# A change to a kernel

A Trainium2 kernel in raw Bass. Each change is traced through the code before it is run; then its result is given, and at the end why.

## The inputs

From the reference program:

~~~python
D_MODEL = 1024
BATCH = 1
SEQ = 512
DEPTH = 2
HEAD_DIM = 64
N_Q_HEADS = 12
N_KV_HEADS_A = 4
N_MEM_HEADS = 4
N_MEM = 256
MIX_WIDTH = (N_Q_HEADS + N_MEM_HEADS) * HEAD_DIM
W_IN_A = (N_Q_HEADS + 2 * N_KV_HEADS_A + N_MEM_HEADS) * HEAD_DIM
W_IN_B = (3 * N_Q_HEADS + N_MEM_HEADS) * HEAD_DIM
WINDOW = 128
BLOCK = 128
GRID_W = 64
NA_ROWS_MAX = 8
NA_COLS = 16
D_FF = -(-8 * D_MODEL // (3 * 256)) * 256
N_LAYERS_A = (DEPTH + 1) // 2
N_LAYERS_B = DEPTH // 2
EPS = 1e-6
NEG_INF = -1e30
N_META = 16
D_CONV = 512
CONV_A_WIDTH = 3
DN_HEADS = 4
DN_HEAD_DIM = 128
DN_DIM = DN_HEADS * DN_HEAD_DIM
DN_CONV_WIDTH = 4
DN_CHUNK = 64
D_MIX = D_CONV + DN_DIM
IN_DIM = 3 * D_CONV + 4 * DN_DIM + 2 * DN_HEADS
SWA_HEADS = 16
SWA_KV_HEADS = 4
SWA_HEAD_DIM = 64
SWA_WINDOW = 128
SWA_BLOCK = 128
D_FF_2 = 2816
FFN_CONV_WIDTH = 3
N_EVEN = (DEPTH + 1) // 2
N_ODD = DEPTH // 2
_drawn_inputs = setup_inputs
def setup_inputs(seed=0):
    out = dict(first_inputs(seed))
    for name, value in second_inputs(seed + 1).items():
        if name != "x":
            out[name + "_2"] = value
    return out
def setup_inputs(seed=0):
    import zlib
    import numpy as np
    out = dict(_drawn_inputs(seed))
    spreads = {}
    factors = {'norm_mix': 3.776,
     'norm_mem': 8.0,
     'sink_a': 78.351,
     'dn_norm_w_2': 3.446,
     'swa_q_norm_w_2': 8.0,
     'swa_k_norm_w_2': 8.0,
     'swa_sinks_2': 8.0}
    for name, (base, spread) in spreads.items():
        noise = np.random.default_rng([zlib.crc32(name.encode()), seed]).standard_normal(out[name].shape)
        drawn = base * np.exp(spread * noise) if base else spread * noise
        out[name] = __import__('jax').numpy.asarray(drawn.astype(out[name].dtype))
    for name, factor in factors.items():
        out[name] = (out[name] * factor).astype(out[name].dtype)
    return out
~~~

## The kernel

This version passes the check below. Parts that the changes do not touch are left out, as marked.

~~~python
import math
from contextlib import ExitStack, contextmanager
import concourse.bass as bass
from concourse import mybir
P = 128
D = 1024
DT = D // P
META = 16
SEQ = 512
TOK = META + SEQ
HALF = TOK // 2
MEM = 256
HD = 64
# ... lines 14 to 16 left out
UP, DOWN = DT, FF_J
EPS = 1e-6
NEG = -1e30
RING = 2
BANK = 512
KEY_STEP = P + META
# ... lines 23 to 25 left out
RPB_R, RPB_C, GRID = 15, 31, 64
# ... lines 27 to 31 left out
class Stage:
    def __init__(self, kind, slab0, pair0, tile0, tn0, ffn0, col0, h, blk=None, pre=None, post=None, to=None,
                 nf=None, nv=None, nt=None, blocks=None, bias=None, sink=None, qt=None, kt=None, group=None, y=None,
                 layer=None, conv=None, y2=None, what=None, n=None):
        self.kind, self.blk, self.layer = kind, blk, layer
        self.slab0, self.pair0 = slab0, pair0
        self.tile0, self.tn0, self.ffn0, self.col0 = tile0, tn0, ffn0, col0
        self.h, self.to, self.pre, self.post = h, to, pre, post
        self.nf, self.nv = nf, nv
        self.nt, self.blocks, self.bias, self.sink = nt, blocks, bias, sink
        self.qt, self.kt, self.group, self.y = qt, kt, group, y
        self.conv, self.y2, self.what, self.n = conv, y2, what, n
class Norm:
    def __init__(self, n, sq0, gain, blk, dual=False):
        self.n, self.sq0, self.gain, self.blk, self.dual = n, sq0, gain, blk, dual
def plan():
    out = []
    c = dict(slab=0, pair=0, tile=0, tn=0, ffn=0, col=0)
    kinds, norms = [], []
    side = [0]
    def slabs(n, size):
        kinds.extend([size] * n)
        c["slab"] += n
    def add(kind, **kw):
        kw.setdefault("h", side[0])
        out.append(Stage(kind, **{k + "0": v for k, v in c.items()}, **kw))
        return out[-1]
    def norm(gain, blk, dual=False):
# ... lines 60 to 62 left out
    def proj(nf, nv, blk):
        add("proj", nf=nf, nv=nv, blk=blk, pre=norms[-1])
        slabs(nf + nv, UP)
        c["col"] += 1
    def att(**kw):
        s = add("att", **kw)
        c["pair"] += kw["nt"] * len(kw["blocks"])
        c["tile"] += kw["nt"]
    def tail(gain, blk, layer, conv, following):
        up = norm(gain, blk)
        add("out", blk=blk, y2=conv and layer == 0, post=up, to=1 - side[0])
        slabs(DT, UP)
        side[0] = 1 - side[0]
        add("ffn", blk=blk, layer=layer, conv=conv, pre=up, post=following and norm(*following), to=side[0])
        for _ in range(FF_G):
# ... lines 78 to 81 left out
    add("memkv", pre=of_mem, post=norm(1, 1))
    slabs(8, UP)
    c["col"] += 1
    a_blocks = [dict(q=META + P * b, nq=P, keys=[(META + P * max(b - 1, 0), P * (min(b + 1, 3) - max(b - 1, 0) + 1))],
                     chunks=[(P * i, P, max(b - 1, 0) + i) for i in range(min(b + 1, 3) - max(b - 1, 0) + 1)],
                     bias=P if b == 0 else 0) for b in range(4)]
    n_blocks = [dict(q=META + P * b, nq=P, keys=[(META, SEQ)], chunks=[(P * i, P, i) for i in range(4)],
                     bias=(RPB_R // 2 - 1 - 2 * b) * GRID) for b in range(4)]
    m_blocks = [dict(q=META + P * b, nq=P, keys=[(0, MEM)], chunks=[(P * i, P, i) for i in range(2)], bias=0)
                for b in range(4)]
    s_blocks = [dict(q=0, nq=META, keys=[(P, META)], chunks=[(0, META, 4)], bias="meta"),
                dict(q=META, nq=P, keys=[(0, KEY_STEP)], chunks=[(0, P, 0), (P, META, 4)], bias="first")]
    for b in range(1, 4):
        s_blocks.append(dict(q=META + P * b, nq=P, keys=[(KEY_STEP * (b - 1), P + KEY_STEP)],
                             chunks=[(0, P, b - 1), (KEY_STEP, P, b), (P, META, 4)], bias="band"))
    proj(10, 2, 1)
    att(nt=6, blocks=a_blocks, bias="alibi", sink=0, qt=0, kt=6, group=3, y=0, layer=0)
    att(nt=2, blocks=m_blocks, bias=None, sink=None, qt=8, kt=0, group=1, y=6, layer=0)
    tail(2, 1, 0, False, (3, 1))
    proj(14, 6, 1)
    att(nt=6, blocks=n_blocks, bias="rpb", sink=None, qt=0, kt=6, group=1, y=0, layer=1)
    att(nt=2, blocks=m_blocks, bias=None, sink=None, qt=12, kt=0, group=1, y=6, layer=1)
    tail(4, 1, 1, False, (6, 2, True))
    add("even", pre=norms[-1])
    slabs(28, UP)
    c["col"] += 1
    add("tn", what="l2", n=8)
    c["tn"] += 8
    add("delta")
    add("tn", what="head", n=4)
# ... lines 112 to 118 stand in the diff
    return out, kinds
def delta_steps(n):
    levels = [s for s in range(1, LEVELS) if (1 << s) < n]
    pe = ["rows", "kk", "kq", "at"]
    dve = ["kc", "vc", "gb", "row", "dcol", "dlast", "dt", "dtm", "dl", "dlm", "a1", "a", "qk", "at",
           "x1", "x", "xt1", "xt"]
    pool = [("am", s) for s in levels]
    act = ["erow", "edec", "elast", "edt", "edl"]
    for s in levels:
# ... lines 128 to 134 left out
def build(nc, d):
# ... lines 136 to 140 left out
    with ctx:
        def sb(name, shape, dt=f32):
            return ctx.enter_context(nc.sbuf_tensor(name, shape, dt))
        def sem(name):
            return ctx.enter_context(nc.semaphore(name))
        x = sb("x", [P, DT, TOK])
        raw = sb("raw", [P, RING, DOWN * P])
        w_hi = sb("w_hi", [P, RING, DOWN * P], f32r)
        w_lo = sb("w_lo", [P, RING, DOWN * P], f32r)
        cst = sb("cst", [P, d["consts"].shape[1]])
        ident, ones, halves, tri = (cst[:, i * P:(i + 1) * P] for i in range(4))
# ... lines 152 to 163 left out
        dn_gain, q_gain, k_gain, eps_col = (vec[:, o + 60 + i:o + 61 + i] for i in range(4))
# ... lines 165 to 190 left out
        h_hi, h_lo, act_hi, act_lo, qk, val = [], [], [], [], [], []
# ... lines 192 to 215 left out
        sq = small("sq", [P, 2, TOK], f32, 4096)
# ... lines 217 to 220 left out
        root = small("root", [P, 2, TOK], f32, 4096 + 2 * TOK)
# ... lines 222 to 233 left out
        after_eq, before = (dn_cst[:, i * P:(i + 1) * P] for i in range(2))
# ... lines 235 to 243 left out
        ps = ctx.enter_context(nc.psum_tensor("ps", [P, 8 * BANK], f32))
        def bank(k):
            return ps[:, k * BANK:(k + 1) * BANK]
        def chunks(blk):
            return {0: [(0, 0, MEM)], 1: [(0, META, SEQ)], 2: [(0, 0, HALF), (BANK, HALF, HALF)]}[blk]
        def acc(s, blk):
            v = ps[:, s * 2 * BANK:(s + 1) * 2 * BANK]
            if blk == 2:
                return v.rearrange("p (c n) -> p c n", c=2)[:, :, 0:HALF]
            return v[:, 0:chunks(blk)[0][2]]
        def halves_of(t, blk):
            return t.rearrange("p (c n) -> p c n", c=2) if blk == 2 else t
        def span(blk):
            return slice(chunks(blk)[0][1], chunks(blk)[-1][1] + chunks(blk)[-1][2])
        def quad(k, n):
            return ps[:, k * BANK:k * BANK + DN_H * n].rearrange("p (h n) -> p h n", h=DN_H)
        def tn_segments(st):
            return {"l2": (qkv, [(0, 4, float(P) ** -0.5), (4, 4, 1.0)], 1.0),
                    "qk": (qk[st.h], [(0, 8, q_gain), (8, 2, k_gain)], 1.0 / HD),
                    "head": (qkv, [(8, 4, dn_gain)], 1.0 / P)}[st.what]
        mem_loaded, cst_loaded, loaded = sem("mem_loaded"), sem("cst_loaded"), sem("loaded")
        raw_full = [sem(f"raw_full{s}") for s in range(RING)]
        hi_done, lo_done, pe_done = sem("hi_done"), sem("lo_done"), sem("pe_done")
        acc_free = [sem(f"acc_free{s}") for s in range(RING)]
# ... lines 268 to 282 left out
        tn_sq, tn_ms, tn_rt, tn_r, tn_out = (sem(n) for n in ("tn_sq", "tn_ms", "tn_rt", "tn_r", "tn_out"))
# ... lines 284 to 289 left out
        COLS = {0: [(0, P), (P, P)], 1: [(META + P * b, P) for b in range(4)],
# ... lines 291 to 334 left out
        def _(sp):
# ... lines 336 to 399 left out
            for s in range(RING):
                sp.wait_ge(acc_free[s], n_slabs // 2)
# ... lines 402 to 404 left out
        def _(pool):
# ... lines 406 to 410 left out
            def stream(upto):
                nonlocal at
                upto = min(upto, n_slabs)
                while at < upto:
# ... lines 415 to 418 left out
                    with pool.Fori(0, (end - at) // 2) as i:
                        for s in range(RING):
                            split_lo(i + q0, s, size)
                    at = end
            def prepare(st):
                nb = len(st.blocks)
                t = slice(0, TOK) if st.bias == "band" else slice(META, TOK)
                def split(hi, lo, src, done):
                    nc.gpsimd.tensor_copy(hi, src).then_inc(hi_staged, 1)
                    pool.wait_ge(hi_staged, done)
                    return nc.gpsimd.tensor_tensor(lo, src, hi.bitcast(f32), ALU.subtract)
# ... lines 430 to 432 left out
                def stage_q(i):
                    read_before(i, s_done)
                    split(q_hi[:, i % 2, t], q_lo[:, i % 2, t], qk[st.h][:, st.qt + i, t], 2 * (i + st.tile0) + 1)
                def stage_k(i):
                    if st.bias == "band":
                        at = i // st.group + st.kt
                        keys = qk[st.h][:, at, META:TOK].rearrange("p (b n) -> p b n", n=P)
                        meta = qk[st.h][:, at, 0:META].unsqueeze(1).to_broadcast([P, 4, META])
                        hi, lo = (k[:, i % 2, :].rearrange("p (b n) -> p b n", n=KEY_STEP) for k in (k_hi, k_lo))
                        nc.gpsimd.tensor_copy(hi[:, :, P:KEY_STEP], meta)
                        nc.gpsimd.tensor_copy(hi[:, :, 0:P], keys).then_inc(hi_staged, 1)
                        pool.wait_ge(hi_staged, 2 * (i + st.tile0) + 2)
                        nc.gpsimd.tensor_tensor(lo[:, :, P:KEY_STEP], meta, hi[:, :, P:KEY_STEP].bitcast(f32),
                                                ALU.subtract)
                        nc.gpsimd.tensor_tensor(lo[:, :, 0:P], keys, hi[:, :, 0:P].bitcast(f32),
                                                ALU.subtract).then_inc(qk_staged, 1)
                        return
                    if st.bias is None:
                        src, kt = mk[:, st.layer, i, :], slice(0, MEM)
                    else:
                        src, kt = qk[st.h][:, i // st.group + st.kt, t], t
                    split(k_hi[:, i % 2, kt], k_lo[:, i % 2, kt], src, 2 * (i + st.tile0) + 2).then_inc(qk_staged, 1)
                def stage_v(i):
                    read_before(i, pv_done)
                    if st.bias is None:
# ... lines 458 to 460 left out
                    n = 2 if st.bias is None else 4
                    last = nc.gpsimd.tensor_copy(v_st[:, i % 2, 0:n, :], src)
                    if st.bias == "band":
# ... lines 464 to 466 left out
                def mask(i):
                    if st.bias != "rpb":
# ... lines 469 to 471 left out
                    for h in range(2):
                        nc.gpsimd.tensor_tensor(
                            bias_sb[:, i % 2, h, :].rearrange("p (r c) -> p r c", c=GRID), rpb_raw[:, h, :, ::-1],
                            grid_mask.unsqueeze(1).to_broadcast([P, RPB_R - 1, GRID]), ALU.add)\
                            .then_inc(rpb_masked, 1)
                return [stage_q, stage_k, stage_v, mask]
            def attend(st, nxt, nv):
                nb = len(st.blocks)
                def y_lo(i, b):
                    c = st.blocks[b]
                    q = slice(c["q"], c["q"] + c["nq"])
                    k = i * nb + (b + st.pair0)
                    pool.wait_ge(y_hi_ready, k + 1)
                    nc.gpsimd.tensor_tensor(h_lo[st.h][:, st.y + i, q], y_sb[:, (i * nb + b) % 2, 0:c["nq"]],
                                            h_hi[st.h][:, st.y + i, q].bitcast(f32), ALU.subtract)\
# ... lines 487 to 496 stand in the diff
                    for s in range(RING):
                        pool.wait_ge(acc_free[s], st.slab0 // 2)
                    chores[2](0)
                    stream(st.slab0 + 2)
                def tile(i, chores, tile0):
                    for b in range(nb):
                        if b < 4 and chores:
                            chores[b](tile0)
# ... lines 505 to 515 left out
            def gated_split(st):
                pool.wait_ge(ba_done, 1)
                for s in range(RING):
                    pool.wait_ge(acc_free[s], st.slab0 // 2)
                for m in range(4):
                    nc.gpsimd.tensor_copy(h_hi[st.h][:, m, :], conv_y[:, m, :]).then_inc(gated_hi, 1)
                    pool.wait_ge(gated_hi, m + 1)
                    nc.gpsimd.tensor_tensor(h_lo[st.h][:, m, :], conv_y[:, m, :], h_hi[st.h][:, m, :].bitcast(f32),
                                            ALU.subtract).then_inc(gated_lo, 1)
            def head_split(st):
                for j in range(4):
                    pool.wait_ge(head_hi, j + 1)
                    nc.gpsimd.tensor_tensor(h_lo[st.h][:, 4 + j, :], normed_o[:, j % 2, :],
                                            h_hi[st.h][:, 4 + j, :].bitcast(f32), ALU.subtract).then_inc(head_lo, 1)
# ... lines 530 to 543 left out
            for n, st in enumerate(stages):
                if st.kind == "tn" and st.what == "l2":
                    stream(st.slab0)
                    gated_split(st)
                    stream(st.slab0 + 2)
                if st.kind == "delta":
                    delta()
                if st.kind == "tn" and st.what == "head":
                    head_split(st)
                if st.kind == "proj":
                    stream(st.slab0 + st.nf + st.nv)
                if st.kind == "att":
                    nxt = stages[n + 1] if stages[n + 1].kind == "att" else None
                    before = next(t for t in reversed(stages[:n]) if t.kind in ("proj", "att"))
                    attend(st, nxt, before.nv)
            stream(n_slabs)
        @block.scalar
        def _(act):
            def split_hi(q, s, size=UP):
                if isinstance(q, int) and 2 * q + s >= n_slabs:
                    return
                act.wait_ge(raw_full[s], 16 * q + 16)
                if not (isinstance(q, int) and q == 0):
                    act.wait_ge(pe_done, 2 * q + s - 1)
                nc.scalar.activation(w_hi[:, s, 0:size * P], raw[:, s, 0:size * P], ACT.Copy).then_inc(hi_done, 1)
# ... lines 569 to 589 left out
            def split_ahead(q0, n, size=UP):
                with act.Fori(0, n) as i:
                    for s in range(RING):
                        split_hi(i + (q0 + 1), s, size)
            def split_and_round(q0, nm, to, size, last):
                for k in range(DT):
                    i, s = k // 2, k % 2
                    split_hi(q0 + 1 + i, s, size if i < DT // 2 - 1 else last)
                    act.wait_ge(acc_free[s], q0 + 1 + i)
                    round_tile(nm, x, h_hi[to], k)
                    square(nm, x, k)
            def root_mean(nm):
                act.wait_ge(ssq_done, nm.n + 1)
                if nm.dual:
# ... lines 604 to 606 left out
                    nc.scalar.activation(rstd_f[:, SEQ_T], rstd_f[:, SEQ_T], ACT.Exp, scale=-0.5).then_inc(f_root, 1)
# ... lines 608 to 611 left out
                    nc.scalar.activation(rstd[:, :], rstd[:, :], ACT.Exp, scale=-0.5).then_inc(f_rstd, 1)
                    return
                t = span(nm.blk)
                nc.scalar.activation(halves_of(rstd[:, t], nm.blk), acc(2, nm.blk), ACT.Ln, scale=1.0 / D,
                                     bias=eps_col).then_inc(ln_ready, 1)
                act.wait_ge(ln_ready, nm.n + 1)
                nc.scalar.activation(rstd[:, t], rstd[:, t], ACT.Exp, scale=-0.5).then_inc(rstd_ready, 1)
            def first_pair(st, table=None):
                q0 = st.slab0 // 2
                split_hi(q0 + 1, 0)
                root_mean(st.pre)
                if table:
                    act.preload_act_table_set(table)
                split_hi(q0 + 1, 1)
# ... lines 626 to 700 left out
            def ffn(st):
                g0 = st.ffn0 * FF_T
                t = span(st.blk)
                for g in range(FF_G):
                    q0 = (st.slab0 + g * (2 * FF_J + DT)) // 2
                    def body(j, ahead):
                        done = j + g0 + g * FF_J
                        split_hi(j + q0 + 1, 0, ahead)
                        if isinstance(j, int) and j == 0 and g == 0:
                            root_mean(st.pre)
# ... lines 711 to 713 left out
                        else:
                            act.wait_ge(acc_free[0], j + q0 + 1)
                        nc.scalar.activation(acc(2, st.blk), acc(2, st.blk), ACT.Silu).then_inc(silu_ready, 1)
                        split_hi(j + q0 + 1, 1, ahead)
                        act.wait_ge(acc_free[1], j + q0 + 1)
                        nc.scalar.activation(halves_of(act_hi[st.h][:, j, t], st.blk), acc(3, st.blk), ACT.Copy)\
# ... lines 720 to 726 left out
                    if g == FF_G - 1 and st.post:
                        split_and_round(q0 + FF_J, st.post, st.to, DOWN, UP)
                    else:
                        split_ahead(q0 + FF_J, DT // 2 - 1, DOWN)
                        for s in range(RING):
                            split_hi(q0 + FF_J + DT // 2, s)
            def even(st):
                q0 = st.slab0 // 2
                first_pair(st, SILU_SET)
                split_ahead(q0 + 1, 5)
                with act.Fori(0, 6) as i:
                    for s in range(RING):
                        split_hi(i + (q0 + 7), s)
                    for s in range(RING):
                        act.wait_ge(ev_conv, 2 * i + s + 1)
                        nc.scalar.activation(qkv[:, 2 * i + s, :], conv[:, s, :], ACT.Silu).then_inc(ev_silu, 1)
                with act.Fori(0, 2) as i:
                    for s in range(RING):
                        split_hi(i + (q0 + 13), s)
                    for s in range(RING):
                        act.wait_ge(acc_free[s], i + (q0 + 13))
                        nc.scalar.activation(zed[:, 2 * i + s, :], zed[:, 2 * i + s, :], ACT.Silu)
                act.preload_act_table_set(ROOT_SET)
                act.wait_ge(ba_dve, 4)
                nc.scalar.activation(dn_s[:, 1, :, :], ba[:, :, 0:DN_H], ACT.Exp, scale=-1.0).then_inc(ba_act, 1)
                nc.scalar.activation(dn_s[:, 3, :, :], dn_s[:, 2, :, :], ACT.Exp).then_inc(ba_act, 1)
# ... lines 753 to 758 stand in the diff
                for start, n, _ in segs:
                    def body(i):
                        for s in range(RING):
                            nc.scalar.activation(sq[:, s, :], buf[:, 2 * i + s + start, :], ACT.Square)\
                                .then_inc(tn_sq, 1)
                        for s in range(RING):
                            j = 2 * i + s + done
                            act.wait_ge(tn_ms, j + 1)
                            if not isinstance(j, int) or j >= 2:
                                act.wait_ge(tn_out, j - 1)
                            nc.scalar.activation(halves_of(root[:, s, :], 2), acc(2 + s, 2), ACT.Ln, scale=scale,
                                                 bias=eps_col).then_inc(tn_rt, 1)
                        for s in range(RING):
                            act.wait_ge(tn_rt, 2 * i + s + done + 1)
                            nc.scalar.activation(root[:, s, :], root[:, s, :], ACT.Exp, scale=-0.5).then_inc(tn_r, 1)
                        if st.what == "head":
                            for s in range(RING):
                                act.wait_ge(head_ready, 2 * i + s + 1)
                                nc.scalar.activation(h_hi[st.h][:, 4 + 2 * i + s, :], normed_o[:, s, :], ACT.Copy)\
# ... lines 778 to 786 stand in the diff
                    done += n
            def delta():
                def chunk(c, n):
                    levels = delta_steps(n)[0]
                    def need(which, name):
                        act.wait_ge((None, d_pe, d_dve, d_act, d_pool)[which], dn_at(which, c, name))
                    need(2, "dlast")
                    nc.scalar.activation(erow[:, :, 0:n], row[:, :, 0:n], ACT.Exp).then_inc(d_act, 1)
                    nc.scalar.activation(edec[0:n, :], dcol[0:n, :], ACT.Exp).then_inc(d_act, 1)
                    nc.scalar.activation(elast[0:n, :], dlast[0:n, :], ACT.Exp).then_inc(d_act, 1)
                    need(2, "dtm")
                    nc.scalar.activation(dt_[0:n, :, 0:n], dt_[0:n, :, 0:n], ACT.Exp).then_inc(d_act, 1)
                    need(2, "dlm")
                    nc.scalar.activation(dl_[0:n, :, 0:n], dl_[0:n, :, 0:n], ACT.Exp).then_inc(d_act, 1)
                    for s in levels:
                        need(1, ("z", s))
                        nc.scalar.activation(z_m[0:n, :, 0:n], quad(4, n)[0:n], ACT.Copy).then_inc(d_act, 1)
                    need(1, "vn")
                    nc.scalar.activation(v_new[0:n, :, :], quad(5, P)[0:n], ACT.Copy).then_inc(d_act, 1)
                chunk(0, META)
                with act.Fori(1, 5) as c:
                    chunk(c, P)
            for st in stages:
                if st.kind == "memkv":
# ... lines 811 to 817 stand in the diff
                    attend(st)
                elif st.kind == "ffn":
                    ffn(st)
                elif st.kind == "even":
                    even(st)
                elif st.kind == "tn":
                    tile_norm(st)
                elif st.kind == "delta":
                    delta()
        @block.tensor
        def _(pe):
            def begin(q, s):
                pe.wait_ge(lo_done, 2 * q + s + 1)
                if not isinstance(q, int) or q >= 1:
                    pe.wait_ge(acc_free[s], q)
            def slab(q, s, blk, hi, lo, nb=UP, made=None, at=0):
                begin(q, s)
                for k in range(nb):
                    if made is not None:
                        pe.wait_ge(made, at + k + 1)
                    wk = slice(k * P, (k + 1) * P)
                    for w, a in ((w_hi, hi), (w_hi, lo), (w_lo, hi)):
                        for po, to, n in chunks(blk):
                            last = nc.tensor.matmul(
                                ps[:, s * 2 * BANK + po:s * 2 * BANK + po + n], w[:, s, wk], a[:, k, to:to + n],
                                start=(k == 0 and w is w_hi and a is hi), stop=(k == nb - 1 and w is w_lo))
                last.then_inc(pe_done, 1)
            def slab_tokens(q, s, toks, hi, lo):
                begin(q, s)
                for j, (t0, n) in enumerate(toks):
                    out = ps[0:n, s * 2 * BANK + j * P:s * 2 * BANK + (j + 1) * P]
                    for k in range(DT):
                        wk = slice(k * P, (k + 1) * P)
                        for w, a in ((w_hi, hi), (w_hi, lo), (w_lo, hi)):
                            last = nc.tensor.matmul(out, a[:, k, t0:t0 + n], w[:, s, wk],
                                                    start=(k == 0 and w is w_hi and a is hi),
                                                    stop=(k == DT - 1 and w is w_lo))
                last.then_inc(pe_done, 1)
            def sum_squares(nm):
                pe.wait_ge(sq_added, nm.sq0 + DT * (1 + nm.dual))
                for po, to, n in chunks(nm.blk):
                    last = nc.tensor.matmul(ps[:, 4 * BANK + po:4 * BANK + po + n], ones,
                                            (sq_sum_f if nm.dual else sq_sum)[:, to:to + n], start=True, stop=True)
                if nm.dual:
                    last = nc.tensor.matmul(bank(6), ones, sq_sum[:, SEQ_T], start=True, stop=True)
                last.then_inc(ssq_done, 1)
            def turn_root(st):
                pe.wait_ge(rstd_ready, st.pre.n + 1)
                for j, (t0, n) in enumerate(COLS[st.pre.blk]):
# ... lines 867 to 869 left out
            def first_pair(st, blk, hi, lo, cols=True):
                q0 = st.slab0 // 2
                slab(q0, 0, blk, hi, lo, made=h_ready, at=DT * st.pre.n)
                sum_squares(st.pre)
                slab(q0, 1, blk, hi, lo)
                if cols:
                    turn_root(st)
            def many(q0, n, blk, hi, lo, **kw):
                with pe.Fori(0, n) as i:
                    for s in range(RING):
                        slab(i + q0, s, blk, hi, lo, **kw)
            def memkv(st):
                pe.wait_ge(cst_loaded, 16)
                for layer in range(2):
                    q = st.slab0 // 2 + 2 * layer
                    if layer == 0:
                        first_pair(st, 0, mem_hi, mem_lo)
                    for s in range(RING * (layer == 1)):
# ... lines 888 to 894 stand in the diff
                toks = [(META + P * b, P) for b in range(4)] + [(0, META)] * (st.blk == 2)
                q0 = (st.slab0 + st.nf) // 2
                if st.nv == 2:
                    for s in range(RING):
                        slab_tokens(q0, s, toks, hi, lo)
                else:
                    with pe.Fori(0, st.nv // 2) as i:
                        for s in range(RING):
                            slab_tokens(i + q0, s, toks, hi, lo)
            def attend(st):
# ... lines 905 to 919 left out
                def turn(p):
                    for h in range(2):
# ... lines 922 to 925 left out
                        for j, (col, n, _) in enumerate(p.c["chunks"]):
# ... lines 927 to 930 left out
                def values(p):
# ... lines 932 to 936 left out
                    cs = p.c["chunks"]
                    pe.wait_ge(pt_ready, 2 * p.count + 2)
                    for j, (_, n, vb) in enumerate(cs):
# ... lines 940 to 953 left out
                for s in range(RING):
                    pe.wait_ge(acc_free[s], st.slab0 // 2)
                if st.bias == "band":
# ... lines 957 to 965 left out
            def ffn(st):
                hi, lo, a_hi, a_lo = h_hi[st.h], h_lo[st.h], act_hi[st.h], act_lo[st.h]
                for g in range(FF_G):
                    q0 = (st.slab0 + g * (2 * FF_J + DT)) // 2
                    if g == 0:
                        first_pair(st, st.blk, hi, lo, cols=False)
                    many(q0 + (g == 0), FF_J - (g == 0), st.blk, hi, lo)
                    for s in range(RING):
                        slab(q0 + FF_J, s, st.blk, a_hi, a_lo, nb=DOWN, made=act_ready,
                             at=st.ffn0 * FF_T + g * FF_J)
                    many(q0 + FF_J + 1, DT // 2 - 1, st.blk, a_hi, a_lo, nb=DOWN)
            def even(st):
                hi, lo = h_hi[st.h], h_lo[st.h]
                first_pair(st, 2, hi, lo)
                many(st.slab0 // 2 + 1, 13, 2, hi, lo)
                pe.wait_ge(ba_dve, 2)
                for c in range(5):
                    n, t0 = (META, 0) if c == 0 else (P, META + P * (c - 1))
                    for k in range(DT):
                        for w, a in ((w_ba_hi, hi), (w_ba_hi, lo), (w_ba_lo, hi)):
                            last = nc.tensor.matmul(bank(4)[0:n, 8 * c:8 * c + 8], a[:, k, t0:t0 + n], w[:, k, :],
                                                    start=(k == 0 and w is w_ba_hi and a is hi),
                                                    stop=(k == DT - 1 and w is w_ba_lo))
                last.then_inc(ba_done, 1)
# ... lines 990 to 996 stand in the diff
                    with pe.Fori(0, n // 2) as i:
                        for s in range(RING):
# ... lines 999 to 1005 stand in the diff
                def chunk(c, n):
                    levels = delta_steps(n)[0]
                    t0 = 0 if isinstance(c, int) else P * c + (META - P)
                    def need(which, name):
                        pe.wait_ge((None, d_pe, d_dve, d_act, d_pool)[which], dn_at(which, c, name))
                    def heads(out, lhs, rhs, inc=True, start=True, stop=True):
                        for h in range(DN_H):
                            last = nc.tensor.matmul(out[:, h, :], lhs(h), rhs(h), start=start, stop=stop)
# ... lines 1014 to 1055 left out
            for st in stages:
# ... lines 1057 to 1062 left out
                elif st.kind == "out":
# ... lines 1064 to 1068 left out
                    many(st.slab0 // 2, DT // 2, st.blk, h_hi[st.h], h_lo[st.h])
# ... lines 1070 to 1078 left out
        def _(dve):
# ... lines 1080 to 1085 left out
            def loop(first, end):
                settle()
                with dve.Fori(first, end) as i:
                    yield i
                    settle()
            def wait(sem_, value):
                settle()
                dve.wait_ge(sem_, value)
            def stt(*a, **kw):
                settle()
                busy[0] = True
                return nc.vector.scalar_tensor_tensor(*a, **kw)
# ... lines 1098 to 1121 left out
            def ended(q, s):
                wait(pe_done, 2 * q + s + 1)
            def clear_sum(nm):
                if nm.n:
                    wait(ssq_done, nm.n)
                fill(sq_sum[:, span(1 if nm.dual else nm.blk)], 0.0)
# ... lines 1128 to 1130 left out
            def rest_of_tile(nm, src, hi, lo, k):
                wait(h_hi_ready, DT * nm.n + k + 1)
                g = gains[:, nm.gain, k:k + 1]
                if not nm.dual:
                    t = span(nm.blk)
                    stt(lo[:, k, t], src[:, k, t], g, hi[:, k, t].bitcast(f32), ALU.mult, ALU.subtract)\
                        .then_inc(h_ready, 1)
                    return
                stt(lo[:, k, META_T], src[:, k, META_T], g, hi[:, k, META_T].bitcast(f32), ALU.mult, ALU.subtract)
                stt(lo[:, k, SEQ_T], src[:, k, SEQ_T], gain_both[:, k:k + 1], hi[:, k, SEQ_T].bitcast(f32),
                    ALU.mult, ALU.subtract).then_inc(h_ready, 1)
            def add_square(nm, k):
                n, blk = nm.sq0 + k * (1 + nm.dual), 1 if nm.dual else nm.blk
                sums = halves_of(sq_sum[:, span(blk)], blk)
                wait(sq_ready, n + 1)
                tt(sums, sums, acc(2 + n % 2, blk), ALU.add).then_inc(sq_added, 1)
                if nm.dual:
                    wait(sq_ready, n + 2)
                    tt(sq_sum_f[:, META_T], sq_sum_f[:, META_T], bank(7)[:, 0:META], ALU.add)
                    tt(sq_sum_f[:, SEQ_T], sq_sum_f[:, SEQ_T], acc(3, 1), ALU.add).then_inc(sq_added, 1)
            def scaled(out, src, nm):
                return tt(out, src, halves_of(rstd[:, span(nm.blk)], nm.blk), ALU.mult)
            def root_cols(st):
                wait(col_done, st.col0 + 1)
                copy(rstd_col[:, 0:2 if st.pre.blk == 0 else 4],
                     col_bank[:, 0:2 if st.pre.blk == 0 else 4, 0])
                if st.pre.blk == 2:
                    copy(rstd_col[0:META, 4:5], col_bank[0:META, 4, 0:1])
            def memkv(st):
                wait(mem_loaded, 16 * N_FIRST)
                tt(gain_both[:, :], gains[:, 5, :], gains[:, 6, :], ALU.mult)
                clear_sum(st.pre)
                for k in range(DT):
                    rest_of_tile(st.pre, mem_in, mem_hi, mem_lo, k)
                for k in range(DT):
                    add_square(st.pre, k)
                wait(rstd_ready, st.pre.n + 1)
                for k in range(DT):
                    layer, s = k // 4, k % 2
                    ended(st.slab0 // 2 + k // 2, s)
                    if k % 4 < 2:
                        scaled(mk[:, layer, s, :], acc(s, 0), st.pre).then_inc(acc_free[s], 1)
                    else:
                        if k == 2:
                            root_cols(st)
                        tt(mv[:, layer, :, s * P:(s + 1) * P], acc(s, 0).rearrange("p (b n) -> p b n", b=2),
                           rstd_col[:, 0:2].unsqueeze(2).to_broadcast([P, 2, P]), ALU.mult).then_inc(acc_free[s], 1)
                    if k == 0:
                        clear_sum(st.post)
                        wait(loaded, 16 * N_LOADS)
                    rest_of_tile(st.post, x, h_hi[st.h], h_lo[st.h], k)
                    add_square(st.post, k)
# ... lines 1183 to 1193 stand in the diff
                    ended(i + q1, s)
                    last = tt(
                        val[st.h][:, 0:4, bass.ds((2 * i + s) * P, P)],
                        bank(2 * s).rearrange("p (b n) -> p b n", b=4),
                        rstd_col[:, 0:4].unsqueeze(2).to_broadcast([P, 4, P]), ALU.mult)
                    if st.blk == 2:
                        last = tt(val[st.h][0:META, 4, bass.ds((2 * i + s) * P, P)], bank(2 * s + 1)[0:META, 0:P],
# ... lines 1201 to 1208 stand in the diff
                            v_tile(i, s)
            def attend(st):
                scale = HD ** -0.5
                def bias(p):
                    c = p.c
                    if st.bias in ("alibi", "rpb"):
                        return bias_sb[:, p.tile_slot, :, c["bias"]:c["bias"] + p.n]
                    m = {"meta": meta_mask, "first": first_mask, "band": band_mask}[c["bias"]]
                    return m.unsqueeze(1).to_broadcast([p.nq, 2, p.n])
                def scores(p):
                    if p.b == 0 and st.bias == "alibi":
                        wait(alibi_full, 16 * p.tile + 16)
                    if p.b == 0 and st.bias == "rpb":
# ... lines 1222 to 1229 left out
                    src = ps[0:p.nq, 2 * p.slot * BANK:2 * (p.slot + 1) * BANK]\
                        .rearrange("p (h n) -> p h n", h=2)[:, :, 0:p.n]
                    if st.bias is None:
                        ts(out, src, scale, None, ALU.mult).then_inc(s_read, 1)
                    else:
                        stt(out, src, scale, bias(p), ALU.mult, ALU.add).then_inc(s_read, 1)
# ... lines 1236 to 1253 left out
                over_pairs(loop, st, step)
# ... lines 1255 to 1258 left out
            def residual(q0, blk, nm, to):
                def add(m, i, s):
                    ended(i + q0, s)
                    xm = halves_of(x[:, m, span(blk)], blk)
                    tt(xm, xm, acc(s, blk), ALU.add).then_inc(acc_free[s], 1)
                if nm is None:
                    with loop(0, DT // 2) as i:
                        for s in range(RING):
                            add(2 * i + s, i, s)
                    return
                clear_sum(nm)
                for m in range(DT):
                    add(m, m // 2, m % 2)
                    rest_of_tile(nm, x, h_hi[to], h_lo[to], m)
                    add_square(nm, m)
            def ffn(st):
                t = span(st.blk)
                turned, prod_ps = acc(2, st.blk), acc(3, st.blk)
                if st.conv:
                    fill(padded[:, 0, 0:3], 0.0)
                wait(rstd_ready, st.pre.n + 1)
                for g in range(FF_G):
                    q0 = (st.slab0 + g * (2 * FF_J + DT)) // 2
                    def body(j):
                        done = j + st.ffn0 * FF_T + g * FF_J
                        ended(j + q0, 0)
                        if st.conv:
# ... lines 1286 to 1288 left out
                            scaled(shifted(2), acc(0, 2), st.pre).then_inc(acc_free[0], 1)
                            ts(turned, shifted(2), w[2], None, ALU.mult)
                            stt(turned, shifted(1), w[1], turned, ALU.mult, ALU.add)
                            stt(turned, shifted(0), w[0], turned, ALU.mult, ALU.add).then_inc(gate_ready, 1)
                        else:
                            scaled(turned, acc(0, st.blk), st.pre).then_inc(acc_free[0], 1)
# ... lines 1295 to 1297 left out
                        tt(prod_ps, halves_of(gated[:, t], st.blk), acc(1, st.blk), ALU.mult)\
                            .then_inc(acc_free[1], 1)
                        wait(act_hi_ready, done + 1)
                        tt(halves_of(act_lo[st.h][:, j, t], st.blk), prod_ps,
                           halves_of(act_hi[st.h][:, j, t].bitcast(f32), st.blk), ALU.subtract).then_inc(act_ready, 1)
# ... lines 1303 to 1318 left out
            def even(st):
# ... lines 1320 to 1333 left out
                with loop(0, 4) as i:
                    ended(i + q0, 0)
                    tt(halves_of(prod[:, :], 2), acc(0, 2), halves_of(rstd_sq[:, :], 2), ALU.mult)\
                        .then_inc(acc_free[0], 1)
                    wait(acc_free[0], i + q0 + 1)
                    ended(i + q0, 1)
                    tt(halves_of(padded[:, 0, 3:3 + TOK], 2), halves_of(prod[:, :], 2), acc(1, 2),
                                            ALU.mult).then_inc(acc_free[1], 1)
                    wait(acc_free[1], i + q0 + 1)
# ... lines 1343 to 1345 left out
                with loop(0, 2) as i:
                    for s in range(RING):
                        ended(i + (q0 + 4), s)
                        v = halves_of(conv_y[:, 2 * i + s, :], 2)
                        tt(v, v, acc(s, 2), ALU.mult).then_inc(acc_free[s], 1)
                def conv_tile(i):
                    for s in range(RING):
                        ended(i + (q0 + 6), s)
                        scaled(halves_of(padded[:, s, 3:3 + TOK], 2), acc(s, 2), st.pre)\
                            .then_inc(acc_free[s], 1)
                        wait(acc_free[s], i + (q0 + 7))
# ... lines 1357 to 1361 left out
                for j in range(4):
                    ended(q0 + 12 + j // 2, j % 2)
                    scaled(halves_of(zed[:, j, :], 2), acc(j % 2, 2), st.pre).then_inc(acc_free[j % 2], 1)
# ... lines 1365 to 1375 left out
                tt(dn_s[:, 0, :, :], ba[:, :, DN_H:8],
                                        dt_bias.unsqueeze(1).to_broadcast([P, 5, DN_H]), ALU.add).then_inc(head_step, 1)
# ... lines 1378 to 1381 left out
                stt(dn_s[:, 3, :, :], dn_s[:, 0, :, :], 0.0, dn_s[:, 3, :, :], ALU.max,
                                               ALU.add).then_inc(head_step, 1)
                ts(dn_s[:, 1, :, :], dn_s[:, 1, :, :], 1.0, None, ALU.add).then_inc(head_step, 1)
# ... lines 1385 to 1390 left out
            def tile_norm(st):
                buf, segs, _ = tn_segments(st)
                done = st.tn0
                for start, n, gain in segs:
                    def body(i):
                        for s in range(RING):
                            j = 2 * i + s + done
                            wait(tn_r, j + 1)
                            tile = buf[:, 2 * i + s + start, :]
                            if st.what != "head":
                                stt(tile, tile, gain, root[:, s, :], ALU.mult, ALU.mult)\
                                    .then_inc(tn_out, 1)
# ... lines 1403 to 1405 left out
                            stt(normed_o[:, s, :], tile, gain, root[:, s, :], ALU.mult, ALU.mult)\
                                .then_inc(tn_out, 1)
# ... lines 1408 to 1415 left out
            def delta():
                def chunk(c, n):
# ... lines 1418 to 1442 left out
                    tt(dt_[sq4], dt_[sq4], all_heads(after_eq), ALU.add).then_inc(d_dve, 1)
                    tt(dl_[sq4], per_token(dcol[0:n, :], n), row[sq4], ALU.subtract).then_inc(d_dve, 1)
                    need(2, "dl")
                    tt(dl_[sq4], dl_[sq4], all_heads(before), ALU.add).then_inc(d_dve, 1)
# ... lines 1447 to 1481 left out
                    tt(state[:, :, :], state[:, :, :], quad(4, P), ALU.add).then_inc(d_dve, 1)
                    copy(qkv[:, 8:12, tok], quad(6, n)).then_inc(d_dve, 1)
                wait(tn_out, 8)
# ... lines 1485 to 1546 left out
        both = np.stack([gate, val], 1).reshape(FF_G, 2 * FF_J, P, DT * P)
# ... lines 1548 to 1556 left out
        both, dn = ffn_slabs(up, down)
# ... lines 1558 to 1600 left out
~~~

## The check

Each version is built for the chip and then run in the instruction-level simulator with its race detector on. The run must end, and the outputs must be finite and agree with the reference within bounds. A version can fail by a data race, a semaphore race, a deadlock, NaN or inf, wrong values, a read of memory that it has not written, or a refusal by the build. The simulator fills memory that was never written with NaN and refuses most reads of bytes that still belong to an earlier tile.

## Change 1, to the kernel above

~~~diff
--- before.py
+++ after.py
@@ -112,7 +112,7 @@
     c["tn"] += 4
     tail(7, 2, 0, True, (8, 2))
     proj(10, 2, 2)
-    add("tn", what="qk", n=10)
+    out[-1].what = "qk"
     c["tn"] += 10
     att(nt=8, blocks=s_blocks, bias="band", sink=1, qt=0, kt=8, group=4, y=0, layer=3)
     tail(9, 2, 1, True, None)
@@ -487,10 +487,11 @@
                         .then_inc(y_lo_ready, 1)
                 chores = prepare(st)
                 if nv:
-                    for s in range(RING):
-                        pool.wait_ge(acc_free[s], (st.slab0 - nv) // 2)
                     if st.bias == "band":
                         pool.wait_ge(tn_out, st.tn0)
+                    else:
+                        for s in range(RING):
+                            pool.wait_ge(acc_free[s], (st.slab0 - nv) // 2)
                     chores[0](0)
                     chores[1](0)
                     chores[3](0)
@@ -753,6 +754,26 @@
                 nc.scalar.activation(ea[:, :], a_log, ACT.Exp).then_inc(ba_act, 1)
                 act.wait_ge(ba_act, 2)
                 nc.scalar.activation(dn_s[:, 3, :, :], dn_s[:, 3, :, :], ACT.Ln, bias=1.0).then_inc(ba_act, 1)
+            def heads_norm(st):
+                _, _, scale = tn_segments(st)
+                q0 = st.slab0 // 2
+                def pair(i):
+                    j = 2 * i + st.tn0
+                    for s in range(RING):
+                        act.wait_ge(acc_free[s], i + q0 + 1)
+                        nc.scalar.activation(sq[:, s, :], qk[st.h][:, 2 * i + s, :], ACT.Square).then_inc(tn_sq, 1)
+                    split_hi(i + (q0 + 2), 0)
+                    for s in range(RING):
+                        act.wait_ge(tn_ms, j + s + 1)
+                        act.wait_ge(tn_out, j + s - 1)
+                        nc.scalar.activation(halves_of(root[:, s, :], 2), acc(2 + s, 2), ACT.Ln, scale=scale,
+                                             bias=eps_col).then_inc(tn_rt, 1)
+                    for s in range(RING):
+                        act.wait_ge(tn_rt, j + s + 1)
+                        nc.scalar.activation(root[:, s, :], root[:, s, :], ACT.Exp, scale=-0.5).then_inc(tn_r, 1)
+                    split_hi(i + (q0 + 2), 1)
+                for i in range(st.nf // 2):
+                    pair(i)
             def tile_norm(st):
                 buf, segs, scale = tn_segments(st)
                 done = st.tn0
@@ -778,9 +799,6 @@
                                     .then_inc(head_hi, 1)
                     if st.what == "l2":
                         act.wait_ge(ev_silu, 12)
-                    if st.what == "qk":
-                        for s in range(RING):
-                            act.wait_ge(acc_free[s], st.slab0 // 2)
                     if st.what == "head":
                         act.wait_ge(d_dve, dn_prev(2, 5))
                     peeled(act.Fori, n // 2, body)
@@ -811,7 +829,10 @@
                     memkv(st)
                 elif st.kind == "proj":
                     first_pair(st)
-                    split_ahead(st.slab0 // 2 + 1, (st.nf + st.nv) // 2 - 1)
+                    if st.what == "qk":
+                        heads_norm(st)
+                    else:
+                        split_ahead(st.slab0 // 2 + 1, (st.nf + st.nv) // 2 - 1)
                 elif st.kind == "out":
                     split_and_round(st.slab0 // 2, st.post, st.to, UP, UP)
                 elif st.kind == "att":
@@ -888,7 +909,29 @@
                         slab(q, s, 0, mem_hi, mem_lo)
                     for s in range(RING):
                         slab_tokens(q + 1, s, [(0, P), (P, P)], mem_hi, mem_lo)
+            def mean_squares(st, i):
+                for s in range(RING):
+                    pe.wait_ge(tn_sq, st.tn0 + 2 * i + s + 1)
+                    for po, to, m in chunks(2):
+                        last = nc.tensor.matmul(ps[:, (4 + 2 * s) * BANK + po:(4 + 2 * s) * BANK + po + m],
+                                                halves, sq[:, s, to:to + m], start=True, stop=True)
+                    last.then_inc(tn_ms, 1)
+            def proj_heads(st):
+                hi, lo = h_hi[st.h], h_lo[st.h]
+                first_pair(st, st.blk, hi, lo)
+                q0, n = st.slab0 // 2, st.nf // 2
+                toks = COLS[2]
+                for i in range(1, n):
+                    slab(q0 + i, 0, st.blk, hi, lo)
+                    mean_squares(st, i - 1)
+                    slab(q0 + i, 1, st.blk, hi, lo)
+                slab_tokens(q0 + n, 0, toks, hi, lo)
+                mean_squares(st, n - 1)
+                slab_tokens(q0 + n, 1, toks, hi, lo)
             def proj(st):
+                if st.what == "qk":
+                    proj_heads(st)
+                    return
                 hi, lo = h_hi[st.h], h_lo[st.h]
                 first_pair(st, st.blk, hi, lo)
                 many(st.slab0 // 2 + 1, st.nf // 2 - 1, st.blk, hi, lo)
@@ -990,7 +1033,6 @@
             def tile_norm(st):
                 buf, segs, _ = tn_segments(st)
                 done = st.tn0
-                matrix = halves if st.what == "qk" else ones
                 if st.what == "l2":
                     pe.wait_ge(ba_dve, 4)
                 for _, n, _ in segs:
@@ -999,7 +1041,7 @@
                             pe.wait_ge(tn_sq, 2 * i + s + done + 1)
                             for po, to, m in chunks(2):
                                 last = nc.tensor.matmul(ps[:, (4 + 2 * s) * BANK + po:(4 + 2 * s) * BANK + po + m],
-                                                        matrix, sq[:, s, to:to + m], start=True, stop=True)
+                                                        ones, sq[:, s, to:to + m], start=True, stop=True)
                             last.then_inc(tn_ms, 1)
                     done += n
             def delta():
@@ -1183,11 +1225,26 @@
             def proj(st):
                 q0 = st.slab0 // 2
                 wait(rstd_ready, st.pre.n + 1)
-                with loop(0, st.nf // 2) as i:
+                def f_tile(i, s):
+                    ended(i + q0, s)
+                    scaled(halves_of(qk[st.h][:, 2 * i + s, span(st.blk)], st.blk), acc(s, st.blk), st.pre)\
+                        .then_inc(acc_free[s], 1)
+                def norm_pair(i):
                     for s in range(RING):
-                        ended(i + q0, s)
-                        scaled(halves_of(qk[st.h][:, 2 * i + s, span(st.blk)], st.blk), acc(s, st.blk), st.pre)\
-                            .then_inc(acc_free[s], 1)
+                        j = 2 * i + s
+                        tile, g = qk[st.h][:, j, :], next(g for a, n, g in tn_segments(st)[1] if a <= j < a + n)
+                        wait(tn_r, st.tn0 + j + 1)
+                        stt(tile, tile, g, root[:, s, :], ALU.mult, ALU.mult).then_inc(tn_out, 1)
+                if st.what == "qk":
+                    for i in range(st.nf // 2):
+                        f_tile(i, 0)
+                        if i:
+                            norm_pair(i - 1)
+                        f_tile(i, 1)
+                else:
+                    with loop(0, st.nf // 2) as i:
+                        for s in range(RING):
+                            f_tile(i, s)
                 q1 = q0 + st.nf // 2
                 root_cols(st)
                 def v_tile(i, s):
@@ -1201,8 +1258,10 @@
                                   rstd_col[0:META, 4:5].to_broadcast([META, P]), ALU.mult)
                     last.then_inc(acc_free[s], 1)
                 if st.nv == 2:
-                    for s in range(RING):
-                        v_tile(0, s)
+                    v_tile(0, 0)
+                    if st.what == "qk":
+                        norm_pair(st.nf // 2 - 1)
+                    v_tile(0, 1)
                 else:
                     with loop(0, st.nv // 2) as i:
                         for s in range(RING):
~~~

### Trace

1. The hunks.
- plan: the "qk" tn stage goes; the last proj gets `what="qk"`. tn0 stays 12 (8 l2, 4 head).
- Pool `attend`: the band case keeps only `tn_out >= 22`.
- ACT `heads_norm`: Square into `sq`, Ln from banks 4-7 into `root`, Exp, `split_hi` interleaved.
- ACT `tile_norm`: drops the qk `acc_free` waits; dispatch calls `heads_norm`.
- PE `mean_squares` (banks 4-7), `proj_heads`; `tile_norm` always uses `ones`.
- DVE `proj`: `f_tile`, `norm_pair` interleaved; `root_cols` keeps its place in the text.

2. Slab counts. nf=10, nv=2, q0=slab0/2; pairs q0..q0+4 are f tiles, q0+5 is values. ACT `first_pair` splits q0+1; `pair(i)` splits q0+2..q0+6. The old `split_ahead(q0+1, 5)` split `i + (q0+1) + 1` = q0+2..q0+6. Same set. `toks = COLS[2]` replaces an explicit list; the entry for 2 is left out (line 291), though `root_cols` puts META at index 4, like the old list.

3. Deadlock? `split_hi(q,s)` waits `pe_done >= 2q+s-1`, the end of slab (q-1,s). Trip i=0:
- ACT Square s=0,1 waits `acc_free[s] >= q0+1`, from DVE `f_tile(0,s)`, which wait for slabs (q0,s).
- `split_hi(q0+2,0)` needs slab (q0+1,0), whose weights `first_pair` split. PE runs it, then `mean_squares(0)` with `tn_sq >= 13, 14`, already given.
- ACT Ln waits `tn_ms >= 13,14`, `tn_out >= 11,12` (head stage). Exp gives `tn_r` 13,14.
- `split_hi(q0+2,1)` needs slab (q0+1,1), which PE issues next; its `begin` needs `acc_free[1] >= q0+1`, met.
- DVE: `f_tile(1,0)`, `norm_pair(0)`, `f_tile(1,1)`; all inputs exist.
Last trip i=4: ACT Squares need `f_tile(4,1)`; `split_hi(q0+6,0)` needs `slab_tokens(q0+5,0)`, whose weights `pair(3)` split. `mean_squares(4)` follows, Ln waits `tn_out >= 19,20` from `norm_pair(3)`, DVE runs `v_tile(0,0)`, `norm_pair(4)`, `v_tile(0,1)`. `split_hi(q0+6,1)` also waits on `raw_full`; the SP refill lines are left out and unchanged. No cycle appears in the printed waits.

4. `sq` reuse. Square of pair i overwrites `sq[:, s]` read by `mean_squares(i-1)`. ACT waited `tn_ms >= j+s+1` in pair i-1 for both slots before its Ln, and `tn_ms` rides on the last matmul. The wait orders it.

5. Banks 4-7, PE write against Ln read. `mean_squares(i)` waits `tn_sq` of pair i. That Square comes on ACT after `act.wait_ge(tn_rt, j+s+1)` of pair i-1, and `tn_rt` is incremented by the Ln itself. Ln(i-1) is therefore complete for both slots.

6. Banks 4-5 hold the pre-norm sum of squares too: `root_mean` reads `acc(2, blk)`, then `act.wait_ge(ln_ready, ...)` precedes everything in `heads_norm`. Earlier DVE `add_square` reads of banks 4-7 end before `sq_added`, which PE waited on in `sum_squares`. Both close on those waits.

7. `root` reuse. Ln of pair i slot s waits `tn_out >= 12+2i+s-1`, that is the count after tile 2(i-1)+s (number 12+2i-2+s+1). Exact match. `qk` tile: `norm_pair` overwrites it after `tn_r`, which follows Square through `tn_sq`, `tn_ms`, `tn_rt`. Gains: j 0-7 take `q_gain`, 8-9 `k_gain`, as in `tn_segments`. Scale 1/HD with `halves`, as before.

8. `col_bank`. PE `first_pair` ends with `turn_root`, which writes the transposed `rstd` columns and increments `col_done`; DVE `root_cols` reads `col_bank[:, 0:4, 0]` after all ten f tiles. The definition of `col_bank` and the body of `turn_root` are left out (lines 291-334, 867-869). What the printed lines fix: `turn_root` is issued after `slab(q0,1)` and before slab (q0+1,0), and the columns survive in the passing code through four more pairs. With blk 2 the slabs write `s*2*BANK + {0, BANK}`, banks 0-3, only the first matmul of each group with `start=True`. `col_bank` is a PE output, so PSUM, and likely lies in banks 4-7. In the passing code nothing touched banks 4-7 between `turn_root` and `root_cols`.

9. After the change. PE order: `turn_root`, slab (q0+1,0), `mean_squares(0)` writes banks 4,5 (s=0) and 6,7 (s=1), columns 0..263 of each, all 128 partitions. So does every later `mean_squares`. DVE `root_cols` runs only after `f_tile(4,1)`, which waits for slab (q0+4,1), issued after `mean_squares(3)`; matmuls complete in program order by the Trainium skill's TensorE page. So `mean_squares(0..3)` certainly land between the write and the read of `col_bank`. If its five columns sit in the first 264 columns of the bank, as a view from the bank start with five entries would at least for entry 0, they are overwritten with sums of squares of q/k.

10. Is that overwrite a race or ordered? `mean_squares(0..3)` come before the read through `pe_done`: ordered, only wrong data. `mean_squares(4)` waits `tn_sq >= 21,22`, which follow `acc_free[s] >= q0+5` from `f_tile(4,s)`. `root_cols` is issued on DVE after `f_tile(4,1)` and increments nothing. PE before it: `slab_tokens(q0+5,0)` waits `acc_free[0] >= q0+5`, from `f_tile(4,0)`, again before `root_cols`. No semaphore links the `root_cols` copies to `mean_squares(4)` in either direction. The PE write to banks 4-7 and the DVE read of `col_bank` are unordered. ACT Ln of pair 3 reads those banks as well, ordered before DVE `norm_pair(3)`, so that pair closes; Ln of pair 4 against `root_cols` is likewise unordered. The Trainium skill's PSUM page counts any two engines on one bank and quadrant as a collision, even at disjoint columns, so the finding holds wherever in banks 4-7 `col_bank` lies.

11. An earlier instance? `turn_root` waits `rstd_ready`; `mean_squares(0)` follows on the same engine. Ln of pair 0 reads banks after `tn_ms`. Nothing unordered there.

12. Pool. `tn_out >= 22` covers all ten normed `qk` tiles for `stage_q` and `stage_k`; `acc_free >= slab0//2` still guards `stage_v`. Pool streams the proj's slabs before `attend`, so the wait on `tn_out` blocks no needed `split_lo`; `split_hi(q0+6, s)` on ACT needs none. The attention stage on PE waits `acc_free[s] >= slab0//2`; `acc_free[1]` comes from `v_tile(0,1)`, after `norm_pair(4)` and so after the last Ln. Its further waits are left out. Whether `sq` and `root` alias other live buffers is set in lines left out; their offsets are unchanged.

13. Table sets: Square, Ln and Exp ran together in the old qk stage, and Copy (`split_hi`) beside `root_mean` in `first_pair`; no new operand type or engine appears, so no build refusal is foreseen.

14. Weighing. No deadlock and no miscounted wait. The fault is the lifetime of `col_bank`: `mean_squares` now writes banks 4-7 while the columns wait to be read. The ordered overwrites give wrong `rstd_col` and wrong values, seen only at the final comparison; the sums are finite and positive. The unordered pair `mean_squares(4)` against `root_cols` exists on every schedule and would be met by the race detector during the run, earlier. The uncertainty is the exact placement of `col_bank`. Forecast: a data race on PSUM, with wrong values second.

Verdict before the run: it fails with a data race (chance of passing: 8 in 100).

### Result

The version failed with a data race.

~~~text
PsumBankConflict: PSUM bank conflict (core 0): PE WRITE(ps) and the earlier DVE READ(ps) both use PSUM bank 7, partitions 0-31, and nothing orders them: the earlier instruction is DVE instruction #1229 and engine PE is only synchronized with DVE instructions through #1227.
Prior Instruction I-16556 : DVE TensorCopy out=[dt.float32@rstd_col_set+4:[[8, 16], [1, 1]]] in=[dt.float32@ps_set+3916:[[4096, 16], [1, 1]]] 
Current Instruction I-11507 :  PE Matmult out=[dt.float32@ps_set+3584:[[4096, 128], [1, 264]]] in=[dt.float32@sq_80_set+792:[[1056, 128], [1, 264]], dt.float32@cst_set+256:[[1008, 128], [1, 128]]] start_tensor_calc=True stop_tensor_calc=True tile_size=(128, 128) tile_position=(0, 0)  update:S[tn_ms]++1
~~~

## Trying a fix

Step 10 found it: `mean_squares(4)` is the PE write at ps 3584, slot 1 in bank 7; the second `root_cols` copy is DVE #1229, reading 3916. PE knows DVE only through #1227. The columns must be read before `f_tile(0, 1)` releases the first bank 7 write.

~~~diff
--- before.py
+++ after.py
@@ -1237,4 +1237,5 @@
                         stt(tile, tile, g, root[:, s, :], ALU.mult, ALU.mult).then_inc(tn_out, 1)
                 if st.what == "qk":
+                    root_cols(st)
                     for i in range(st.nf // 2):
                         f_tile(i, 0)
@@ -1246,6 +1247,6 @@
                         for s in range(RING):
                             f_tile(i, s)
+                    root_cols(st)
                 q1 = q0 + st.nf // 2
-                root_cols(st)
                 def v_tile(i, s):
                     ended(i + q1, s)
~~~

Both copies now precede `f_tile(0, 0)` on DVE, so `acc_free`, then `tn_sq`, order them before every `mean_squares` write and every Ln of `heads_norm`. `turn_root` follows slab (q0, 1), which needs no `acc_free` from this stage, so the `col_done` wait should close no cycle. No count changes. The risks left are unprinted aliases of `sq`, `root` or `rstd_col`, and a later fault that the race hid. Chance of passing: 84 in 100.

The patched version passed the check.

The run confirms that reading the columns earlier ends the conflict and that the `col_done` wait closes no cycle; the patched version was not run on a chip. The patch cures the fault but orders more than bank 7 needs: `f_tile(0, 0)` now waits through `root_cols` for slab (q0, 1) and `turn_root`. Reading before `f_tile(0, 1)` would do for bank 7. The "must" before the patch is too strong for entry 4: a read of it between `norm_pair(3)` and `f_tile(4, 1)` would also be ordered, after `mean_squares(3)` through `tn_r` and before the bank 7 write of `mean_squares(4)` through `acc_free[1]` and `tn_sq`, and its column is not overwritten (not run). For entries 0 to 3, whose place is not printed, the early read is the safe choice. The other proj stages keep their order.

## Why change 1 failed

The deciding rule comes from the Trainium skill's page "PSUM — Partial Sum Buffer": two engines on one bank and quadrant must be ordered, whatever the columns. In the original kernel the qk stage's Squares waited `acc_free[s] >= st.slab0 // 2`, given by `v_tile` after `root_cols`. By the same page a chip would be harmed when the accesses overlap: status 1004 and wrong reads (not run).

The trace in hindsight. Step 10 decided it: nothing links the `root_cols` copies to `mean_squares(4)`, at any column. Steps 8 to 10 rested on the left-out `col_bank`; the message places its entry 4 in bank 7 at column 332, outside 0..263. The overwrite that step 9 puts under a condition and steps 10 and 14 state as wrong data does not reach entry 4 and stays unshown for entries 0 to 3; the patched version reads all five before any `mean_squares` write. Step 3 holds: `split_hi(q0+6,0)` waits `pe_done >= 2(q0+6)-1` = 2q0+11, the count at the end of `slab_tokens(q0+5,0)`.

To carry over. When new matmuls are interleaved into a stage and write PSUM banks that were idle there, list every result still parked in those banks and check that its read is ordered, one way or the other, against every new access by another engine, by bank and quadrant rather than by column, and that no new write to its own bytes comes before that read.
